# A change to a kernel

A Trainium2 kernel in raw Bass. Each change is traced through the code before it is run; then its result is given, and at the end why.

## The inputs

From the reference program:

~~~python
D_MODEL = 2048
BATCH = 1
SEQ = 256
DEPTH = 1
GMLP_WIDTH = 1024
GMLP_GROUPS = 8
GMLP_GROUP_DIM = GMLP_WIDTH // GMLP_GROUPS
CHUNK = 128
ATTN_HEADS = 8
HEAD_DIM = 128
ATTN_WIDTH = ATTN_HEADS * HEAD_DIM
Q_LORA_RANK = 512
IDX_HEADS = 16
IDX_HEAD_DIM = 64
IDX_ROPE_DIM = 32
INDEX_TOPK = 256
QUERY_BLOCK = 128
ROPE_THETA = 10000.0
FFN_HIDDEN = -(-8 * D_MODEL // (3 * 256)) * 256
N_MOD = 6
NORM_EPS = 1e-6
COL_UV = 0
COL_QLAT = COL_UV + 2 * GMLP_WIDTH
COL_K = COL_QLAT + Q_LORA_RANK
COL_V = COL_K + ATTN_WIDTH
COL_KIDX = COL_V + ATTN_WIDTH
COL_IDXW = COL_KIDX + IDX_HEAD_DIM
COL_GATE = COL_IDXW + IDX_HEADS
IN_COLS = COL_GATE + 2 * D_MODEL
DEPTH_2 = 2
N_A_LAYERS = DEPTH_2 // 2
N_B_LAYERS = DEPTH_2 - N_A_LAYERS
RMS_EPS = 1e-6
E_A = D_MODEL
POOL_WINDOWS = (2, 4, 8, 16)
N_POOL_GROUPS = len(POOL_WINDOWS)
POOL_GROUP_DIM = E_A // N_POOL_GROUPS
HEADS_PER_GROUP = D_MODEL // HEAD_DIM
DILATED_PAIRS = ((128, 1), (512, 4), (2048, 16))
NEG_INF = -1e30
def setup_inputs(seed=0):
    out = dict(first_inputs(seed))
    for name, value in second_inputs(seed + 1).items():
        if name != "x":
            out[name + "_2"] = value
    return out
def setup_inputs(seed=0):
    import zlib
    import numpy as np
    out = dict(_drawn_inputs(seed))
    spreads = {}
    factors = {'gmlp_ln_b': 8.0, 'kidx_ln_b': 5.438, 'norm_kv_2': 3.58, 'norm_b_2': 3.432}
    for name, (base, spread) in spreads.items():
        noise = np.random.default_rng([zlib.crc32(name.encode()), seed]).standard_normal(out[name].shape)
        drawn = base * np.exp(spread * noise) if base else spread * noise
        out[name] = __import__('jax').numpy.asarray(drawn.astype(out[name].dtype))
    for name, factor in factors.items():
        out[name] = (out[name] * factor).astype(out[name].dtype)
    return out
~~~

## The kernel

This version passes the check below. Parts that the changes do not touch are left out, as marked.

~~~python
from contextlib import ExitStack, contextmanager
import numpy as np
import concourse.bass as bass
from concourse import mybir
F32 = mybir.dt.float32
F32R = mybir.dt.float32r
BF16 = mybir.dt.bfloat16
ALU = mybir.AluOpType
ACT = mybir.ActivationFunctionType
AX_X = mybir.AxisListType.X
P = 128
TT = 2
T = TT * P
D = 2048
KD = D // P
N = 512
UNIT = 1024
RING = 4
# ... lines 19 to 23 left out
FFN = 5632
FT = FFN // N
FK = FFN // P
# ... lines 27 to 53 left out
HALF_TILES = KD // 2
# ... lines 55 to 63 left out
MERGE0, OUT0, FFN0 = GATES0 + 64, GATES0 + 96, GATES0 + 128
# ... lines 65 to 69 left out
FFN_MOD = 5
# ... lines 71 to 84 left out
MODS = {unit: 1 for unit in LATE[RING_LATE:]}
LATE_SUMS = [LATE[b * KD + KD - 1] + 3 * half for b in range(LATE_WIDE) for half in range(2)]
TAKES = [unit + 5 for unit in LATE_SUMS]
RING_MODS = START_UNITS + RING_LATE
# ... lines 89 to 91 left out
TILES_BEFORE_MERGE = TILES_BEFORE_GATES + 8
TILES_BEFORE_OUT = TILES_BEFORE_MERGE + 8
# ... lines 94 to 108 left out
class Counts:
    def __init__(self):
        self.n, self.turn, self.steps = {}, None, {}
    def at(self, name, div=1):
# ... lines 113 to 118 left out
    def up(self, name, k=1, div=1):
        self.n[name] = self.n.get(name, 0) + k
        return self.at(name, div)
# ... lines 122 to 125 left out
    def loop(self, engine, turns, **steps):
        first = dict(self.n)
        self.steps = steps
        with engine.Fori(0, turns) as turn:
            self.turn = turn
            yield turn
        self.turn, self.steps = None, {}
        done = {k: v - first.get(k, 0) for k, v in self.n.items() if v != first.get(k, 0)}
        assert done == steps, (done, steps)
        for k, s in steps.items():
            self.n[k] = first.get(k, 0) + turns * s
def two_blocks(nc, x_in, fm_in, row_in, table_in, mask1_in, mask2_in, pool_in, ws_in, kidx_in,
               wa, wb, wc, out):
    with ExitStack() as ctx:
        def sem(name):
            return ctx.enter_context(nc.semaphore(name))
# ... lines 142 to 148 left out
        raw = sb("raw", [P, RING, UNIT])
        hi = sb("hi", [P, RING, UNIT], F32R)
# ... lines 151 to 154 left out
        tok = sb("tok", [P, 2, TT, N])
# ... lines 156 to 179 left out
        sgt = sb("sgt", [P, TT, N])
        h_at = top[0]
        Hh = sb("Hh", [P, KD, T], F32R)
        Hl = sb("Hl", [P, KD, T], F32R)
# ... lines 184 to 233 left out
        hidh = sb("hidh", [P, FK, T], F32R, at=free)
        hidl = sb("hidl", [P, FK, T], F32R, at=free + FK * T * 4)
        macc_end = sb("macc_end", [P, UNIT], at=free + 2 * FK * T * 4)
# ... lines 237 to 248 left out
        sums = [u[:].rearrange("p a (b t) -> p (a b) t", b=2), tok[:, 0].rearrange("p a (b t) -> p (a b) t", b=2)]
# ... lines 250 to 260 left out
        assert max(end1, top[0], free + 2 * FK * T * 4 + UNIT * 4) <= nc.sbuf_usable_end, (
            end1, top[0], free + 2 * FK * T * 4 + UNIT * 4, nc.sbuf_usable_end)
# ... lines 263 to 279 left out
        start_scaled = sem("start_scaled")
        memory_set = sem("memory_set")
        ws_ready = sem("ws_ready")
        unit_split = sem("unit_split")
        hi_ready = sem("hi_ready")
        unit_used = sem("unit_used")
        acc_free = [sem(f"acc_free{i}") for i in range(4)]
        tb_free = [sem(f"tb_free{i}") for i in range(4)]
        tok_ready = sem("tok_ready")
# ... lines 289 to 294 stand in the diff
        uv_summed = sem("uv_summed")
        z_ready = sem("z_ready")
        in_split = sem("in_split")
        in_hi = sem("in_hi")
        in_scaled = sem("in_scaled")
        var_ready = sem("var_ready")
        std_ready = sem("std_ready")
        ssq_ready = sem("ssq_ready")
        rstd_ready = sem("rstd_ready")
# ... lines 304 to 343 left out
        def cols(start, n):
            return bass.ds(start, n) if not isinstance(start, int) else slice(start, start + n)
        def vec(name, k, n=1):
            return fm[:, cols(k + FM[name], n)]
        def late_sums(block):
            if block >= LATE_WIDE - 2:
                return (macc_end, macc_tok)[block % 2][:]
            return macc[:, block % 2, :]
        def part_at(part, tt):
            if part < 2:
                return k_part[:, part, tt, :]
# ... lines 355 to 360 stand in the diff
            sp.dma_start(fm[:], fm_in).then_inc(fm_loaded, 16)
            c = Counts()
            def load(src):
                s = c.slot("unit", RING)
                unit = c.n.get("unit", 0)
                if RING <= unit < RING + FIRST_UNITS:
                    sp.wait_ge(unit_used, unit + 1)
                elif unit >= RING:
                    sp.wait_ge(unit_split, c.at("unit") - (RING - 1))
                sp.dma_start(raw[:, s, 0:src.shape[-1]], src).then_inc(raw_loaded[s], 16)
# ... lines 371 to 387 left out
            def stream(w, first, units):
                turns = (units - first) // RING
                with c.loop(sp, turns, unit=RING) as turn:
                    for j in range(RING):
                        load(w[bass.ds(turn * RING + (first + j), 1)].rearrange("a p n -> (a p) n"))
                for i in range(first + turns * RING, units):
# ... lines 394 to 403 left out
            for unit in range(FIRST_UNITS, FFN0):
# ... lines 405 to 409 left out
            stream(wa, RING_MODS + FFN0, STREAM)
# ... lines 411 to 418 left out
        def _(pool):
# ... lines 420 to 425 left out
            for tt in range(TT):
                ins = pool.tensor_scalar(kn[:, tt, :], kx[:, tt, 0:IDIM], mv[:, tt, 0:1], rstd[:, tt:tt + 1],
                                         ALU.subtract, ALU.mult)
# ... lines 429 to 434 left out
            ih = IROPE // 2
            pool.wait_ge(const_in, 5 * 16)
            pool.wait_ge(kn_step, 3)
            pool.tensor_tensor(kr[:, :, 0:ih], kn[:, :, ih:IROPE], iropeS[:, :, 0:ih], ALU.mult)
            pool.tensor_tensor(kr[:, :, ih:IROPE], kn[:, :, 0:ih], iropeS[:, :, ih:IROPE], ALU.mult)
            pool.tensor_copy(kd[:, :, IROPE:IDIM], kn[:, :, IROPE:IDIM])
            pool.tensor_tensor(kd[:, :, 0:IROPE], kn[:, :, 0:IROPE], iropeC[:], ALU.mult).then_inc(kn_step, 1)
            pool.wait_ge(kn_step, 4)
            pool.tensor_tensor(kd[:, :, 0:IROPE], kd[:, :, 0:IROPE], kr[:], ALU.add).then_inc(kn_step, 1)
# ... lines 444 to 449 stand in the diff
            def split(units, n_wide=UNIT):
                for _ in range(units):
                    n = 4 * 80 if c.n.get("unit", 0) in NARROW else n_wide
                    c.up("raw", MODS.get(c.n.get("unit", 0), 0))
                    r, s = c.slot("raw", RING), c.slot("unit", RING)
                    act.wait_ge(raw_loaded[r], c.at("raw", RING) * 16 + 16)
                    c.up("raw")
                    act.wait_ge(unit_used, c.at("unit") + 1)
                    act.activation(hi[:, s, 0:n], raw[:, r, 0:n], ACT.Copy).then_inc(hi_ready, 1)
                    c.up("unit")
            def split_to(unit, n=UNIT):
                split(unit - c.n.get("unit", 0), n)
            def tile_done(ahead=RING):
                act.wait_ge(unit_used, c.at("unit") + (RING - ahead))
# ... lines 464 to 466 left out
            def take_hi(dst, k, b, gain=None, last=True):
                if gain is None:
                    ins = act.activation(dst[:, cols(k, 2), :], tb[:, b, :].rearrange("p (k t) -> p k t", k=2), ACT.Copy)
                else:
                    for j in range(2):
                        ins = act.activation(dst[:, cols(k + j, 1), :], tb[:, b:b + 1, j * T:(j + 1) * T], ACT.Copy,
# ... lines 473 to 475 left out
            def take_hi_tile(dst, k, gain=None):
                for b in range(2):
                    act.wait_ge(tr_split, c.up("split"))
                    take_hi(dst, k + 2 * b, b, gain and (lambda j, b=b: gain(2 * b + j)))
            def copy_tile(dst, k):
                for b in range(2):
                    act.wait_ge(tr_copy, c.up("copy"))
                    act.activation(dst[:, cols(k + 2 * b, 2), :], tb[:, b, :].rearrange("p (k t) -> p k t", k=2),
                                   ACT.Copy).then_inc(tb_free[b], 1)
            def read_out(dst_of, pair, func=ACT.Copy, scaled=False):
                for tt in range(TT):
                    ins = act.activation(dst_of(tt), acc[:, 2 * pair + tt, :], func,
                                         scale=rstd[:, tt:tt + 1] if scaled else 1.0)
                    ins.then_inc(acc_free[2 * pair + tt], 1)
            def square_tile(pair, col):
                tile_done(3)
                for tt in range(TT):
                    act.activation(junk[:, tt, :], acc[:, 2 * pair + tt, :], ACT.Square,
                                   accum_out=ssqp[:, tt, cols(col, 1)]).then_inc(evac, 1)
# ... lines 495 to 501 left out
            def chunk(i):
                return slice(i * N, (i + 1) * N)
            def store_gate(i):
                act.wait_ge(row_ready, c.up("row"))
                act.activation(gate_row[:], tb[0:KD, 2, 0:P], ACT.Copy).then_inc(row_copied, 1)
# ... lines 507 to 512 left out
            def square_x():
                for i in range(2):
                    n = slice(i * D // 2, (i + 1) * D // 2)
# ... lines 516 to 521 left out
            def put_by(part):
                finished(4 if part == 0 else 2 + 2 * part + 1)
                for tt in range(TT):
                    b = 2 * (part % 2) + tt
                    act.activation(part_at(part, tt), acc[:, b, :], ACT.Copy).then_inc(acc_free[b], 1)
# ... lines 527 to 529 left out
            def scale_first():
# ... lines 531 to 534 left out
                act.activation(Hh[:, 0:2, :], xnT[:, 0:2, :], ACT.Copy).then_inc(in_hi, 1)
# ... lines 536 to 540 left out
            def scale_in(q):
# ... lines 542 to 546 left out
                act.activation(Hh[:, 4 * q:4 * q + 4, :], xnT[:, 4 * q:4 * q + 4, :], ACT.Copy).then_inc(in_hi, 1)
# ... lines 548 to 556 left out
            for n in (slice(0, D // 2), slice(D // 2, D)):
                for tt in range(TT):
                    act.activation(xn[:, tt, n], x[:, tt, n], ACT.Copy, scale=rstd[:, tt:tt + 1]).then_inc(start_normed, 1)
            for k in range(KD // 2):
                act.wait_ge(tr_copy, c.up("copy"))
                act.activation(xnT[:, 2 * k:2 * k + 2, :], tb[:, k % 3, :].rearrange("p (k t) -> p k t", k=2), ACT.Copy)\
# ... lines 563 to 567 left out
            c.up("raw", FIRST_UNITS)
# ... lines 569 to 599 left out
            act.activation(kxT[0:80, :], tb[0:80, 2, 0:T], ACT.Copy).then_inc(tb_free[2], 1)
            split_to(K3B)
            act.wait_ge(tr_copy, c.up("copy"))
            act.activation(kx[:], tb[:, 2, 0:TT * 80].rearrange("p (t n) -> p t n", t=TT), ACT.Copy).then_inc(tb_free[2], 1)
            split_to(K3B + 1)
            take_hi_tile(qlath, 0, lambda j: vec("qlat_g", j))
# ... lines 606 to 620 left out
            act.activation(kT2[0:64, 0, :], tb[0:64, 2, 0:T], ACT.Copy)
            act.activation(kT2[64:128, 1, :], tb[64:128, 2, 0:T], ACT.Copy).then_inc(tb_free[2], 1)
# ... lines 623 to 644 left out
            for upto in range(GATES0 + 10, MERGE0 + 6):
# ... lines 646 to 649 left out
                if since_exp == 0 and 0 <= exp_of < HEADS1:
                    for tt, at in ((0, slice(T, T + P)), (1, slice(0, T))):
# ... lines 652 to 655 left out
                if since_turn == 0 and 0 <= turn_of < HEADS1:
                    act.wait_ge(tr_copy, c.up("copy"))
                    act.activation(pt1[:], tb[:, 1, 0:384], ACT.Copy).then_inc(tb_free[1], 1)
                if 0 <= upto - TURN0 - 4 < 6:
                    act.wait_ge(tr_split, c.up("split"))
                    take_hi(Hh, 2 * (upto - TURN0 - 4), (upto - TURN0) % 2)
                if upto >= MERGE0 + 4:
                    act.wait_ge(tr_split, c.up("split"))
                    take_hi(Hh, 12 + 2 * (upto - MERGE0 - 4), upto % 2)
                if since == 0 and n >= 0:
                    finished(GATES0 + 8 * n + 7)
                    read_out(lambda tt: sg[:, tt, n * N:(n + 1) * N], n % 2, ACT.Sigmoid)
            for j in range(4):
# ... lines 669 to 672 left out
                take_hi_tile(mergedh, j * 4)
# ... lines 674 to 683 left out
            split_to(FFN0)
# ... lines 685 to 699 left out
            finished(FFN0 - 1)
# ... lines 701 to 709 left out
            def take_scaled(k):
                act.wait_ge(tr_split, c.up("split"))
# ... lines 712 to 714 left out
            def scale_x(i):
                for tt in range(TT):
                    ins = act.activation(mix[:, tt, chunk(i)], x[:, tt, chunk(i)], ACT.Copy, scale=rstd2[:, tt:tt + 1])
                ins.then_inc(xs_ready, 1)
            assert c.n["split"] == TURNED_BEFORE_FFN
            act.wait_ge(tr_split, c.up("split"))
            scaled_hi(0, 0, 0).then_inc(first_hi, 1)
            act.wait_ge(tr_split, c.up("split"))
            act.wait_ge(first_scaled, 1)
            scaled_hi(1, 1, 0).then_inc(tr_hi, 1)
            for k in (1, 2):
                take_scaled(k)
            act.wait_ge(half_rstd, c.up("rstd", 2 * TT))
            scale_x(2)
            split(1)
            take_scaled(3)
            split(1)
            scale_x(3)
# ... lines 733 to 752 stand in the diff
                if t == 0:
                    load_root()
                split(1)
            split(FK // 2 - RING)
            base = c.up("base")
            for tt in range(TT):
                if tt == 0:
                    act.wait_ge(half_done, c.up("half"))
                else:
                    tile_done(1)
                act.activation(junk[:, tt, :], acc[:, 2 + tt, :], ACT.Square, accum_out=ssqp[:, tt, 3:4]).then_inc(half_squared, 1)
# ... lines 764 to 767 left out
            def take_pair(k):
                act.wait_ge(tr_split, c.up("split"))
                take_hi(Hh, 2 * k, (k + 1) % 4, lambda j: vec("norm_a", 2 * k + j))
            def square_half(i, tt):
                n = slice(i * D // 2, (i + 1) * D // 2)
# ... lines 773 to 777 left out
            for kt in range(2):
                act.wait_ge(tr_split, c.up("split"))
                act.activation(Hh[:, kt, :], tb[:, kt, 0:T], ACT.Copy, scale=vec("norm_a", kt)).then_inc(first_normed, 1)
# ... lines 781 to 793 left out
            def pooled_group(g, first=8):
                split(first)
                tile_done()
                act.wait_ge(pool_split, g)
                read_out(lambda tt: u[:, tt, :], 0, scaled=True)
                for b in range(2):
                    act.wait_ge(u_turned, c.up("u_turned"))
                    act.activation(uT[:, 2 * b:2 * b + 2, :], tb[:, 2 + b, :].rearrange("p (k t) -> p k t", k=2), ACT.Copy)\
# ... lines 802 to 804 left out
                tile_done()
                read_out(lambda tt: sgt[:, tt, :], 1, ACT.Silu, scaled=True)
                split(4)
                take_hi_tile(zh, g * 4, lambda j: vec("scale_a", g * 4 + j))
            pooled_group(0, 8 + 4 - 9)
            with c.loop(act, 3, unit=20, raw=20, split=2, u_turned=2) as g:
                pooled_group(g + 1)
            c.n["acc0"] = c.n["acc1"] = TILES_BEFORE_OUT_A // 2
            split(1)
            with c.loop(act, 2, unit=16, raw=16, split=4, acc0=1, acc1=1) as i:
                for e in range(2):
                    split(7)
                    n = c.up(f"acc{e}")
                    for tt in range(TT):
                        act.wait_ge(acc_free[2 * e + tt], n + 1)
                        act.activation(x[:, tt, cols((i * 2 + e) * N, N)], tok[:, e, tt, :], ACT.Copy)
                        ins = act.activation(junk[:, tt, :], tok[:, e, tt, :], ACT.Square, accum_out=ssqp[:, tt, cols(i * 2 + e, 1)])
                    ins.then_inc(evac, 1)
                    for b in range(2):
                        act.wait_ge(tr_split, c.up("split"))
# ... lines 825 to 832 left out
            with c.loop(act, 4, unit=16, raw=16, copy=2) as i:
# ... lines 834 to 836 left out
                tile_done()
                read_out(lambda tt: v2[:, tt, cols(i * N, N)], 1, scaled=True)
                split(2)
            def take_queries(n):
                b, g = divmod(n, NG)
                split_to(QUERIES_AT[n] + 5)
                for bank in range(2):
                    act.wait_ge(tr_copy, c.up("copy"))
                    k = 2 * bank * NG + g
                    act.activation(qT2[b % 2][:, k:k + NG + 1:NG, :], tb[:, bank, :].rearrange("p (k t) -> p k t", k=2), ACT.Copy)\
                        .then_inc(tb_free[bank], 1)
            def exponents(head):
                split_to(SCORES_AT[head] + 5)
                for tt, at in ((1, slice(0, NG * T)), (0, slice(NG * T, NG * (T + P)))):
# ... lines 851 to 854 left out
            def take_keys(head):
                split_to(SCORES_AT[head] + 3 + 4)
                act.wait_ge(tr_copy, c.up("copy"))
                act.activation(pt2[:], tb[:, 3, 0:384], ACT.Copy).then_inc(tb_free[3], 1)
            def gate(i):
                split_to(GATE_B + 8 * i + 12)
                tile_done()
                read_out(lambda tt: sgt[:, tt, :], i % 2, ACT.Silu, scaled=True)
            for b in range(HEADS2 // Q_HEADS + 1):
# ... lines 864 to 876 left out
                else:
                    split_to(GATE_TURNED_AT[0] + 4)
                    take_hi_tile(Hh, 0)
# ... lines 880 to 887 left out
                else:
                    split_to(GATE_TURNED_AT[1] + 4)
                    take_hi_tile(Hh, 4)
# ... lines 891 to 898 left out
            take_hi_tile(Hh, 8)
            gate(3)
            take_hi_tile(Hh, 12)
# ... lines 902 to 905 left out
            c.n["acc0"] = c.n["acc1"] = TILES_BEFORE_OUT_B // 2
            for i in range(3):
                split(8)
                n = c.up(f"acc{i % 2}")
                for tt in range(TT):
                    act.wait_ge(acc_free[2 * (i % 2) + tt], n + 1)
# ... lines 912 to 916 left out
            n = c.up("acc1")
            base = c.up("base")
            for tt in range(TT):
                act.wait_ge(acc_free[2 + tt], n + 1)
# ... lines 921 to 930 left out
        def _(dve):
# ... lines 932 to 935 left out
            def split(units, n_wide=UNIT):
                for _ in range(units):
                    n = 4 * 80 if c.n.get("unit", 0) in NARROW else n_wide
                    if c.n.get("unit", 0) in TAKES:
                        add_up_block()
                    for q, kt in START_AT.get(c.n.get("unit", 0), ()):
                        start_unit(q, kt)
                    if c.n.get("unit", 0) in LATE:
                        late_unit(LATE.index(c.n["unit"]))
                    r, s = c.slot("raw", RING), c.slot("unit", RING)
                    dve.wait_ge(hi_ready, c.up("unit"))
                    dve.tensor_tensor(lo[:, s, 0:n], raw[:, r, 0:n], hi[:, s, 0:n].bitcast(F32), ALU.subtract)\
                        .then_inc(unit_split, 1)
                    c.up("raw")
            def split_to(unit, n=UNIT):
                split(unit - c.n.get("unit", 0), n)
            def tile_done(ahead=RING):
                dve.wait_ge(unit_used, c.at("unit") + (RING - ahead))
            def late_unit(i):
# ... lines 955 to 969 left out
                else:
                    s = c.slot("raw", RING)
                    dve.wait_ge(raw_loaded[s], c.at("raw", RING) * 16 + 16)
# ... lines 973 to 1021 left out
            def rotate(pair, dst, heads, dim, half, cos, sin, width=N, src=None):
# ... lines 1023 to 1025 left out
                for tt in range(TT):
# ... lines 1027 to 1034 left out
                    if src is None:
                        ins.then_inc(acc_free[2 * pair + tt], 1)
# ... lines 1037 to 1052 left out
            def take_lo_tile(dst, src_hi, k, gain=None, banks=(0, 1)):
                for i, b in enumerate(banks):
                    dve.wait_ge(tr_hi, c.up("hi"))
                    take_lo(dst, src_hi, k + 2 * i, b, gain and (lambda j, i=i: gain(2 * i + j)))
# ... lines 1057 to 1082 left out
            def start_rows(m):
                half, s = m // HALF_TILES, m % START_SLOTS
                dst = macc[:, 0, half * N:(half + 1) * N]
                first = m == (0, HALF_TILES + 1)[half]
# ... lines 1087 to 1153 left out
            dve.tensor_tensor(Hl[:, 0:2, :], xnT[:, 0:2, :], Hh[:, 0:2, :].bitcast(F32), ALU.subtract).then_inc(in_split, 1)
# ... lines 1155 to 1157 left out
            def add_part(q, part, pair, last):
                dve.wait_ge(unit_used, RING + last + 1)
                for tt in range(TT):
                    dve.wait_ge(acc_free[2 * (part % 2) + tt], part // 2 + 2)
                    dve.tensor_tensor(part_at(part, tt), acc[:, 2 * pair + tt, :], part_at(part, tt), ALU.add)                        .then_inc(acc_free[2 * pair + tt], 1)
# ... lines 1163 to 1185 left out
            for tt in range(TT):
                dve.wait_ge(acc_free[tt], (QUARTERS - 1) * PARTS // 2 + 2)
# ... lines 1188 to 1200 left out
            for tt in range(TT):
                dve.wait_ge(acc_free[tt], (QUARTERS - 1) * PARTS // 2 + 3)
# ... lines 1203 to 1213 left out
            def add_uv(part):
                last = UV3 + 4 * (part - 4) + 1
                add_part(QUARTERS - 1, part, 1, last)
                dve.wait_ge(acc_free[3], TILES_BEFORE_GATES // 2 - 4 + part - 3 + 1)
# ... lines 1218 to 1247 left out
            for tt in range(TT):
                ins = dve.scalar_tensor_tensor(z[:, tt, 0:GW], z[:, tt, 0:GW], mv[:, tt, 0:1], ln_g[:], ALU.subtract, ALU.mult)
# ... lines 1250 to 1254 left out
            def gate_u(first):
                for g in range(first, first + 4):
# ... lines 1257 to 1265 left out
            diagonal = (slice(T, T + P), slice(P, T))
# ... lines 1267 to 1287 left out
            def attended(head):
                dve.wait_ge(o_ready, c.up("o"))
                for tt in range(TT):
                    ins = dve.tensor_scalar(O1[:, tt, cols(head * HD, HD)], tb[:, 2, tt * P:(tt + 1) * P],
# ... lines 1292 to 1307 left out
            for k in range(6):
                split_to(TURN0 + k + 5)
                dve.wait_ge(tr_hi, c.up("hi"))
                take_lo(Hl, Hh, 2 * k, k % 2)
            def merge_a(j):
                split_to(MERGE0 + 8 * j + 7)
                tile_done(3)
                for tt in range(TT):
                    dve.tensor_tensor(tok[:, j % 2, tt, :], acc[:, tt, :], sg[:, tt, cols(j * N, N)], ALU.mult)\
                        .then_inc(acc_free[tt], 1)
            def merge_b(j):
                split_to(MERGE0 + 8 * j + 11)
                tile_done(3)
                for tt in range(TT):
                    dve.tensor_tensor(sgt[:, tt, :], acc[:, 2 + tt, :], sg[:, tt, cols(j * N + D, N)], ALU.mult)\
                        .then_inc(acc_free[2 + tt], 1)
                for tt in range(TT):
                    dve.wait_ge(acc_free[2 + tt], j + (TILES_BEFORE_MERGE // 2 + 2))
                    ins = dve.tensor_tensor(tok[:, j % 2, tt, :], tok[:, j % 2, tt, :], sgt[:, tt, :], ALU.add)
                ins.then_inc(tok_ready, 1)
                split_to(MERGE0 + 8 * j + 14)
                take_lo_tile(mergedl, mergedh, j * 4)
            for k in range(2):
                split_to(MERGE0 + k + 5)
                dve.wait_ge(tr_hi, c.up("hi"))
                take_lo(Hl, Hh, 12 + 2 * k, k)
# ... lines 1334 to 1338 left out
            def gated_tile(dst, gains, pair, col):
                dve.wait_ge(gate_loaded, 16 if gains is gm1 else 32)
                for tt in range(TT):
                    dve.wait_ge(evac, c.up("evac"))
                    dve.tensor_tensor(dst[:, tt, cols(col, N)], acc[:, 2 * pair + tt, :], gains[:, cols(col, N)], ALU.mult)\
                        .then_inc(acc_free[2 * pair + tt], 1)
            def add_normed(src):
                sum_squares()
                rms(D)
                for n in (slice(0, D // 2), slice(D // 2, D)):
# ... lines 1349 to 1354 left out
            split_to(FFN0)
            add_bias(SCALE_F, 2 * KD)
            dve.scalar_tensor_tensor(fA[:], modfm[:, SCALE_F:SCALE_F + KD], 1.0, vec("g_pre_ffn", 0, KD), ALU.add, ALU.mult)
            base_of(slice(0, TT))
            dve.wait_ge(x_loaded, 16)
            c.up("half")
            def add_out(tt):
                dve.wait_ge(half_squared, c.up("squared"))
                dve.tensor_tensor(mix[:, tt, 3 * N:], acc[:, 2 + tt, :], gm1[:, 3 * N:], ALU.mult).then_inc(acc_free[2 + tt], 1)
                half_inverse(rstd, tt)
                dve.wait_ge(acc_free[2 + tt], TILES_BEFORE_OUT // 2 + 3)
# ... lines 1366 to 1373 left out
            def sum_x(tt):
                dve.wait_ge(half_squared, c.up("squared", 4) - 1)
                base_of(slice(tt, tt + 1))
# ... lines 1377 to 1383 left out
            def scaled(kt, b, at, k):
                return dve.tensor_scalar(sgt[:, k % 2, kt % 2 * T:(kt % 2 + 1) * T], tb[:, b, at:at + T], fA[:, kt:kt + 1],
                                         modfm[:, SHIFT_F + kt:SHIFT_F + kt + 1], ALU.mult, ALU.add)
            def split_x(k):
                return dve.tensor_tensor(Hl[:, 2 * k:2 * k + 2, :], sgt[:, k % 2, :].rearrange("p (k t) -> p k t", k=2),
                                         Hh[:, 2 * k:2 * k + 2, :].bitcast(F32), ALU.subtract)
            dve.wait_ge(tr_split, TURNED_BEFORE_FFN + 2)
            scaled(1, 1, 0, 0).then_inc(first_scaled, 1)
            dve.wait_ge(first_hi, 1)
            chain(scaled(0, 0, 0, 0))
            dve.wait_ge(tr_hi, c.up("hi"))
            split_x(0).then_inc(tb_free[0], 1)
            dve.sem_inc(tb_free[1], 1)
            split(1)
            for k in range(1, KD // 2):
                dve.wait_ge(tr_hi, c.up("hi"))
                for j in range(2):
                    ins = scaled(2 * k + j, (k + 1) % 4, j * T, k)
# ... lines 1402 to 1423 stand in the diff
            c.up("half")
            def add_to(tt, n):
                dve.scalar_tensor_tensor(x[:, tt, n], fmix[:, tt, n], rstd[:, tt:tt + 1], x[:, tt, n], ALU.mult, ALU.add)\
                    .then_inc(x3_ready, 1)
            def last_chunk(tt):
                dve.tensor_tensor(fmix[:, tt, 3 * N:], acc[:, 2 + tt, :], gm2[:, 3 * N:], ALU.mult).then_inc(acc_free[2 + tt], 1)
            def take_pair(k):
                dve.wait_ge(tr_hi, c.up("hi"))
                take_lo(Hl, Hh, 2 * k, (k + 1) % 4, lambda j: vec("norm_a", 2 * k + j))
# ... lines 1433 to 1437 left out
            dve.wait_ge(acc_free[2], TILES_BEFORE_DOWN // 2 + 3)
# ... lines 1439 to 1441 left out
            add_to(1, slice(0, 2 * P))
            add_to(1, slice(2 * P, N))
            add_to(1, chunk(1))
            for kt in range(2):
                dve.wait_ge(first_normed, kt + 1)
                dve.scalar_tensor_tensor(Hl[:, kt, :], tb[:, kt, 0:T], vec("norm_a", kt), Hh[:, kt, :].bitcast(F32),
                                         ALU.mult, ALU.subtract).then_inc(tb_free[kt], 1)
# ... lines 1449 to 1452 left out
            dve.wait_ge(acc_free[3], TILES_BEFORE_DOWN // 2 + 3)
# ... lines 1454 to 1461 left out
            def pooled_group(g, first=8):
                window = WINDOWS[g]
                start = c.n["unit"] + first
                def split_one():
                    split(1, N if c.n["unit"] >= start + 4 else UNIT)
                split(first + 1)
# ... lines 1468 to 1481 left out
                dve.tensor_tensor(early, early, uT[:, :, 0:window - 1], ALU.subtract)
                chain(dve.scalar_tensor_tensor(late, late, 1.0 / window, uT[:, :, window - 1:], ALU.mult, ALU.subtract))
                split_one()
                chain(dve.tensor_copy(ph[:], now))
                dve.tensor_tensor(pl[:], now, ph[:].bitcast(F32), ALU.subtract).then_inc(pool_split, 1)
# ... lines 1487 to 1489 left out
                tile_done()
                for tt in range(TT):
                    dve.tensor_tensor(tok[:, 1, tt, :], tb[:, 2 + tt, :], sgt[:, tt, :], ALU.mult).then_inc(tb_free[2 + tt], 1)
                take_lo_tile(zl, zh, g * 4, lambda j: vec("scale_a", g * 4 + j))
# ... lines 1494 to 1497 left out
            with c.loop(dve, 2, unit=16, raw=16, hi=4) as i:
                for e in range(2):
                    split(7)
                    tile_done()
                    t = i * 2 + e
                    for tt in range(TT):
                        dve.tensor_tensor(tok[:, e, tt, :], acc[:, 2 * e + tt, :], x[:, tt, cols(t * N, N)], ALU.add)\
                            .then_inc(acc_free[2 * e + tt], 1)
                    for b in range(2):
                        k = t * 4 + 2 * b
                        dve.wait_ge(tr_hi, c.up("hi"))
                        take_lo(Hl, Hh, k, b, lambda j: vec("norm_kv", k + j), last=False)
# ... lines 1510 to 1521 left out
            with c.loop(dve, 4, unit=16, raw=16, copy=2, chain=2):
                split(5)
                tile_done(3)
                dve.wait_ge(tr_copy, c.at("copy"))
                c.up("copy", 2)
                rotate(0, lambda tt: tok[:, 0, tt, :], 4, HD, HD // 2, ropeC, ropeS)
# ... lines 1528 to 1530 left out
            def turn_queries(n):
# ... lines 1532 to 1534 left out
                rotate(n % 2, lambda tt: tok[:, 0, tt, :], 4, HD, HD // 2, ropeC, ropeS)
            def softmax(head):
# ... lines 1537 to 1539 left out
                masked_scores(att2, (
# ... lines 1541 to 1544 left out
                    ((1, slice(0, S1)), (0, slice(S1, S1 + NG * P))))
# ... lines 1546 to 1554 left out
            def attended(head):
                split_to(SCORES_AT[head] + 4 + 4)
                dve.wait_ge(o_ready, c.up("o"))
                for tt in range(TT):
                    ins = dve.tensor_scalar(O2[:, tt, cols(head * HD, HD)], tb[:, 2, tt * P:(tt + 1) * P], resum[:, tt:tt + 1],
                                            None, ALU.mult)
                ins.then_inc(tb_free[2], 1)
            def gated(i):
                split_to(GATE_B + 8 * i + 12)
                for tt in range(TT):
                    dve.wait_ge(acc_free[2 * (i % 2) + tt], (TILES_BEFORE_OUT_B - 4 + i) // 2 + 2)
                    ins = dve.tensor_tensor(tok[:, 0, tt, :], O2[:, tt, i * N:(i + 1) * N], sgt[:, tt, :], ALU.mult)
                ins.then_inc(tok_ready, 1)
            def gated_lo(i):
                split_to(GATE_TURNED_AT[i] + 5)
                take_lo_tile(Hl, Hh, 4 * i)
# ... lines 1571 to 1605 left out
            for i in range(3):
# ... lines 1607 to 1609 left out
                for tt in range(TT):
                    dve.tensor_tensor(x[:, tt, n], acc[:, 2 * (i % 2) + tt, :], x[:, tt, n], ALU.add)\
                        .then_inc(acc_free[2 * (i % 2) + tt], 1)
                dve.wait_ge(row_loaded, 6 * 16)
                for tt in range(TT):
                    dve.wait_ge(acc_free[2 * (i % 2) + tt], TILES_BEFORE_OUT_B // 2 + i // 2 + 2)
# ... lines 1616 to 1620 left out
            for tt in range(TT):
# ... lines 1622 to 1625 left out
                dve.tensor_tensor(x[:, tt, n], acc[:, 2 + tt, :], x[:, tt, n], ALU.add).then_inc(acc_free[2 + tt], 1)
# ... lines 1627 to 1632 left out
        def _(pe):
# ... lines 1634 to 1638 left out
            for b in range(4):
                pe.sem_inc(acc_free[b], 1)
# ... lines 1641 to 1652 left out
            def open_tile(pair, n=N):
                for tt in range(TT):
                    pe.wait_ge(acc_free[2 * pair + tt], c.at(f"acc{pair}") + 1)
                c.up(f"acc{pair}")
                return lambda tt: acc[:, 2 * pair + tt, 0:n]
            def unit(dst, h, l, k, kts, n, first, last, between=None):
# ... lines 1659 to 1661 left out
                pe.wait_ge(unit_split, c.at("raw"))
# ... lines 1663 to 1665 left out
            def tile(h, l, pair, units, n=N, kts=2, k=0, dst=None, before={}, after={}, between=None):
                if dst is None:
                    dst = open_tile(pair, n)
                for i in range(units):
                    if i in before:
                        before[i]()
                    unit(dst, h, l, k + kts * i, kts, n, i == 0, i == units - 1, between if i == 0 else None)
                    if i in after:
                        after[i]()
# ... lines 1675 to 1699 left out
            def read_out(pair):
                for tt in range(TT):
                    pe.wait_ge(acc_free[2 * pair + tt], c.at(f"acc{pair}") + 1)
            def taken(*banks):
# ... lines 1704 to 1717 left out
            def transpose_tok(slot, done):
                transpose_tile(lambda tt: tok[:, slot, tt, :], done)
            def turned(slot, done=tr_copy):
                pe.wait_ge(tok_ready, c.up("tok"))
# ... lines 1722 to 1735 left out
            def gate_rows_out(i):
                pe.wait_ge(gate_ready, i + 1)
                fill(2)
                pe.transpose(tb[0:KD, 2, 0:P], fG[:], ident[:]).then_inc(row_ready, 1)
# ... lines 1740 to 1779 left out
            def index_unit(q):
# ... lines 1781 to 1783 left out
                pe.wait_ge(unit_split, c.at("raw"))
# ... lines 1785 to 1807 left out
            def unsplit_unit(dst):
                s = c.slot("unit", RING)
                c.up("raw")
                c.up("unit")
                pe.wait_ge(raw_loaded[s], 16)
                for k in range(2):
                    pe.wait_ge(start_scaled, k + 1)
                    for tt in range(TT):
                        mm = pe.matmul(dst(tt), xnT[:, k, tt * P:(tt + 1) * P], raw[:, s, k * N:(k + 1) * N], start=k == 0, stop=False)
# ... lines 1817 to 1826 left out
            for dst in first_parts:
                unit(dst, Hh, Hl, 2, 2, N, False, True)
            for part in range(2, PARTS):
                part_tile(0, part % 2, before={0: lambda: start_sum(1)} if part == PARTS - 1 else {})
            index_unit(0)
            for q in range(1, QUARTERS - 1):
                pe.wait_ge(in_split, q + 2)
                latent(q)
                for part in range(PARTS):
                    part_tile(q, part % 2, before={1: lambda: start_sum(q + 1)} if part == 6 else {})
# ... lines 1837 to 1842 left out
            def latent_turned():
                taken(0, 1)
                transpose_tok(0, tr_split)
# ... lines 1846 to 1851 left out
            def logits(q):
                if q == 0:
                    taken(0, 1, 2)
                if q == IH // 2:
                    taken(0, 1)
# ... lines 1857 to 1865 left out
            part_tile(q3, 0, after={1: index_weights})
            part_tile(q3, 1, after={0: latent_turned})
            part_tile(q3, 0, after={1: lambda: turned(1)})
            part_tile(q3, 1)
            tile(qlath, qlatl, 0, 2)
            part_tile(q3, 1, after={0: lambda: turned(0)})
            def keys_and_queries():
                index_keys()
                turned(1)
            tile(qlath, qlatl, 0, 2, after={0: keys_and_queries})
            part_tile(q3, 1, after={0: lambda: logits(0), 1: lambda: logits(1)})
            def query_turned(slot, q):
                turned(slot)
                logits(q)
            tile(qlath, qlatl, 0, 2, after={0: lambda: query_turned(0, 2), 1: lambda: logits(3)})
            part_tile(q3, 1, after={0: lambda: logits(4), 1: lambda: logits(5)})
            tile(qlath, qlatl, 0, 2, after={0: lambda: query_turned(1, 6), 1: lambda: logits(7)})
            part_tile(q3, 1, after={0: lambda: logits(8), 1: lambda: logits(9)})
            def spatial(first):
                if first == 0:
# ... lines 1886 to 1888 left out
                for g in range(first, first + 4):
# ... lines 1890 to 1907 left out
            def output(head):
                taken(1)
                fill(2)
                vh = lambda tt: v[:, tt, cols(head * HD, HD)]
# ... lines 1912 to 1914 left out
            def after_gate(u):
                if u == GATES0:
                    turned(0)
# ... lines 1918 to 1931 left out
            def turn_y(k):
                if k < 4:
                    src = lambda tt, j: z[:, tt, GW + (2 * k + j) * P:GW + (2 * k + j + 1) * P]
                else:
                    if k % 2 == 0:
                        taken(2)
                    src = lambda tt, j: O1[:, tt, (2 * k - 8 + j) * P:(2 * k - 7 + j) * P]
                transpose_pair(src, k % 2, tr_split)
                split_y.append((tb_free[k % 2], c.at(f"tb{k % 2}") + 1))
            for n in range(HEADS1):
                tile(Hh, Hl, n % 2, 8, after={i: (lambda u=GATES0 + 8 * n + i: after_gate(u)) for i in range(8)})
            def when_split(units):
                return {j: (lambda j=j: pe.wait_ge(*units[j])) for j in range(len(units))}
            split_now = lambda: taken(0, 1)
            tile(Hh, Hl, 0, 4, before=when_split(split_y[0:4]), after={0: lambda: turn_y(6), 1: lambda: turn_y(7)})
            tile(Hh, Hl, 1, 4, k=8, before=when_split(split_y[4:8]))
            for j in range(1, 4):
                tile(Hh, Hl, 0, 4, after={2: lambda: turned((j - 1) % 2, tr_split)})
                tile(Hh, Hl, 1, 4, k=8, after={0: lambda: gate_rows_out(0)} if j == 2 else {})
            hooks = {2: lambda: turned(1, tr_split)}
            for t in range(3):
                tile(mergedh, mergedl, t % 2, 8, before={6: split_now} if t == 0 else {}, after=hooks if t == 0 else {})
            assert LATE_SUMS[2 * (LATE_WIDE - 2) - 1] < FFN0 - RING
            tile_by_halves(mergedh, mergedl, 1, 8)
            read_out(0)
# ... lines 1957 to 1959 left out
            def turn_x(k):
# ... lines 1961 to 1965 left out
                transpose_pair(lambda tt, j: mix[:, tt, (2 * k + j) * P:(2 * k + j + 1) * P], b, tr_split)
                split_by.append((tb_free[b], c.at(f"tb{b}") + 1))
            pe.wait_ge(xn_ready, 3)
            for k in range(2):
                fill(k)
                for tt in range(TT):
                    ins = pe.transpose(tb[:, k, tt * P:(tt + 1) * P], mix[:, tt, k * P:(k + 1) * P], ident[:])
                ins.then_inc(tr_split, 1)
            split_by.append((tb_free[0], c.at("tb0") + 1))
            turn_x(1)
# ... lines 1976 to 2000 stand in the diff
                    tile_by_halves(hidh, hidl, 1, FK // 2)
            pe.wait_ge(mod_taken, c.at("late") + SUMS)
            read_out(0)
            keep_warm(0, 9, hidh, hidl)
            split_by = []
            def turn_x3(k):
                pe.wait_ge(x3_ready, 6 + k // 2)
                b = (k + 1) % 4
                transpose_pair(lambda tt, j: x[:, tt, (2 * k + j) * P:(2 * k + j + 1) * P], b, tr_split)
                split_by.append((tb_free[b], c.at(f"tb{b}") + 1))
            pe.wait_ge(x3_ready, 4 + 1)
            for k in range(2):
# ... lines 2013 to 2015 left out
                ins.then_inc(tr_split, 1)
            split_by.append((tb_free[0], c.at("tb0") + 1))
            second_x3 = tb_free[1], c.at("tb1") + 1
            turn_x3(1)
            turn_x3(2)
            def pooling_group(g, before={}, after={}, between=None):
                def pooled():
                    read_out(0)
# ... lines 2024 to 2029 left out
                tile(Hh, Hl, 0, 8, before=before, after=after, between=between)
                tile(Hh, Hl, 1, 8, after={0: pooled})
                tile(ph, pl, None, 4, kts=1, dst=lambda tt: tb[:, 2 + tt, :], before={0: group_banks})
            def last_group():
                taken(2, 3)
                transpose_tok(1, tr_split)
            pooling_group(0, before={k: (lambda k=k: pe.wait_ge(*split_by[k])) for k in range(KD // 2)},
                          after={k: (lambda k=k: turn_x3(k + 3)) for k in range(KD // 2 - 3)},
                          between=lambda: pe.wait_ge(*second_x3))
            with c.loop(pe, 3, unit=20, raw=20, acc0=1, acc1=1, tb0=1, tb1=1, tb2=2, tb3=2) as g:
                pooling_group(g + 1, after={1: last_group})
            with c.loop(pe, 2, unit=16, raw=16, acc0=1, acc1=1, tb0=2, tb1=2):
                for e in range(2):
                    def last_tile():
                        taken(2, 3)
                        read_out(1 - e)
                        transpose_tok(1 - e, tr_split)
                    tile(zh, zl, e, 8, before={6: split_now}, after={1: last_tile})
            def last_out():
                read_out(1)
                transpose_tok(1, tr_split)
            tile(Hh, Hl, 0, 8, before={6: split_now}, after={1: last_out})
            tile(Hh, Hl, 1, 8, after={1: lambda: turned(0)})
            with c.loop(pe, 3, unit=16, raw=16, acc0=1, acc1=1, tb0=1, tb1=1, tok=1):
                tile(Hh, Hl, 0, 8)
                tile(Hh, Hl, 1, 8, after={1: lambda: turned(0)})
            def turned_queries(n):
                pe.wait_ge(tok_ready, c.up("tok"))
# ... lines 2058 to 2076 left out
            def output(head):
                taken(3)
# ... lines 2079 to 2083 left out
            def attention_after(unit):
# ... lines 2085 to 2095 left out
                if unit in GATE_TURNED_AT:
                    turned(0, tr_split)
            for t in range(Q_TILES + 4):
                tile(hbh, hbl, t % 2, 8, after={i: (lambda u=QB + 8 * t + i: attention_after(u)) for i in range(8)})
            for t in range(4):
                if t == 0:
                    tile(Hh, Hl, 0, 8, before={6: split_now}, after={1: lambda: turned(0, tr_split)})
                elif t < 3:
                    tile(Hh, Hl, t % 2, 8)
                else:
                    tile_by_halves(Hh, Hl, 1, 8)
# ... lines 2107 to 2125 left out
def _layout(a):
# ... lines 2127 to 2174 left out
    stream, at, first = [wmod[0:RING_MODS], wa[0:min(MODS)]], RING_MODS, min(MODS)
    for unit in sorted(MODS):
        stream += [wa[first:unit], wmod[at:at + 1]]
        at, first = at + 1, unit
# ... lines 2179 to 2199 left out
~~~

## The check

Each version is built for the chip and then run in the instruction-level simulator with its race detector on. The run must end, and the outputs must be finite and agree with the reference within bounds. A version can fail by a data race, a semaphore race, a deadlock, NaN or inf, wrong values, a read of memory that it has not written, or a refusal by the build. The simulator fills memory that was never written with NaN and refuses most reads of bytes that still belong to an earlier tile. The race detector takes semaphore waits and drains, with what follows from them, as order. Queue order serves between TensorE's matmuls and transposes, except in the row-tile case below; on another engine it does not order a compute instruction's write after an earlier compute instruction's read, whatever the distance. It also counts as data races, when nothing orders them, two engines on one PSUM bank and 32-partition quadrant, reads included; two matmuls from different row tiles of one tiling mode into one bank and quadrant; and two Pool instructions in which different Q7 cores both read or both write the same 16 partitions, the cores being counted from each operand's start partition. A wait on an engine's compute instruction covers its earlier compute instructions. Most reads of SBUF or PSUM bytes last written under another tensor's name are refused, padding included.

## Change 1, to the kernel above

~~~diff
--- before.py
+++ after.py
@@ -289,6 +289,10 @@
         tr_split = sem("tr_split")
         tr_hi = sem("tr_hi")
         tr_copy = sem("tr_copy")
+        hid_blocks = sem("hid_blocks")
+        hid_turned = sem("hid_turned")
+        hid_hi = sem("hid_hi")
+        hid_split = sem("hid_split")
         u_turned = sem("u_turned")
         u_taken = sem("u_taken")
         pool_split = sem("pool_split")
@@ -355,6 +359,10 @@
             if part < 4:
                 return v[:, tt, (part - 2) * N:(part - 1) * N]
             return z[:, tt, (part - 4) * N:(part - 3) * N]
+        blocks_out = sgt[:].rearrange("p a (j m) -> p (a j) m", j=2)
+        blocks_in = tok[:, 0].rearrange("p a (i m) -> p (a i) m", i=2)
+        def turned_half(tt):
+            return blocks_in[:, :, tt * P:(tt + 1) * P].rearrange("p i (k t) -> p k i t", k=4)
         block = ctx.enter_context(nc.Block())
         @block.sync
         def _(sp):
@@ -444,6 +452,12 @@
             pool.tensor_scalar(kx[:, :, IDIM:], kx[:, :, IDIM:], IDX_SCALE, None, ALU.mult)
             pool.wait_ge(kn_step, 5)
             pool.tensor_copy(kd[:, :, IDIM:], kd[:, :, 0:IDIM]).then_inc(kidx_ready, 1)
+            for n in range(FT):
+                pool.wait_ge(hid_blocks, n + 1)
+                for i in range(4):
+                    for j in range(4):
+                        pool.dma_start(blocks_in[32 * j:32 * j + 32, i, :], blocks_out[32 * i:32 * i + 32, j, :])\
+                            .then_inc(hid_turned, 16)
         @block.scalar
         def _(act):
             c = Counts()
@@ -733,20 +747,29 @@
             for k in range(4, KD // 2):
                 take_scaled(k)
                 split(1)
-            def hidden(n, first=8):
-                split(first)
+            def hidden_hi(n, turned):
+                act.wait_ge(hid_turned, turned)
+                for tt in range(TT):
+                    act.activation(hidh[:, cols(n * 4, 4), tt * P:(tt + 1) * P].rearrange("p k (i t) -> p k i t", i=4),
+                                   turned_half(tt), ACT.Copy).then_inc(hid_hi, 1)
+            def hidden(n, turned):
+                split(16)
+                hidden_hi(n, turned)
                 tile_done()
                 read_out(lambda tt: sgt[:, tt, :], 0, ACT.Silu)
-                split(8)
-                take_hi_tile(hidh, n * 4)
-            hidden(0, FFN0 + 12 - c.n["unit"])
-            for n in range(1, FFN_MOD):
-                hidden(n)
-            with c.loop(act, FT - FFN_MOD, unit=16, raw=16, split=2) as n:
-                hidden(n + FFN_MOD)
+            split_to(FFN0 + 12)
+            tile_done()
+            read_out(lambda tt: sgt[:, tt, :], 0, ACT.Silu)
+            for n in range(FFN_MOD - 1):
+                hidden(n, 256 * (n + 1))
+            with c.loop(act, FT - FFN_MOD, unit=16, raw=16) as n:
+                hidden(n + (FFN_MOD - 1), n * 256 + 256 * FFN_MOD)
+            split(8)
             store_gate(1)
             split(4)
             load_gate(gm2, 1)
+            split(4)
+            hidden_hi(FT - 1, 256 * FT)
             for t in range(3):
                 split(FK // 2 - (5 if t == 0 else 1))
                 square_tile(t % 2, t)
@@ -1402,22 +1425,39 @@
                 chain(ins)
                 split_x(k).then_inc(tb_free[(k + 1) % 4], 1)
                 split(1)
-            def hidden(n, units=16):
-                split(units - 2)
+            def hidden_lo(n, taken):
+                for tt in range(TT):
+                    dve.wait_ge(hid_hi, taken + tt + 1)
+                    at = slice(tt * P, (tt + 1) * P)
+                    four = lambda ap: ap.rearrange("p k (i t) -> p k i t", i=4)
+                    ins = dve.tensor_tensor(four(hidl[:, cols(n * 4, 4), at]), turned_half(tt),
+                                            four(hidh[:, cols(n * 4, 4), at].bitcast(F32)), ALU.subtract)
+                ins.then_inc(hid_split, 1)
+            def hidden(units=6):
+                split(units)
                 tile_done(2)
                 for tt in range(TT):
                     dve.tensor_tensor(tok[:, 0, tt, :], acc[:, 2 + tt, :], sgt[:, tt, :], ALU.mult).then_inc(acc_free[2 + tt], 1)
-                split(2)
-                take_lo_tile(hidl, hidh, n * 4)
-            hidden(0, FFN0 + 20 - c.n["unit"])
+                n = c.up("hidden")
+                for tt in range(TT):
+                    dve.wait_ge(acc_free[2 + tt], n + (TILES_BEFORE_OUT // 2 + 3))
+                for tt in range(TT):
+                    ins = dve.transpose(blocks_out[:, :, tt * P:(tt + 1) * P].rearrange("p j (k t) -> p j k t", k=4),
+                                        tok[:, 0, tt, :].rearrange("p (k j c) -> p j k c", k=4, j=4))
+                ins.then_inc(hid_blocks, 1)
+                split(10)
+            hidden(FFN0 + 18 - c.n["unit"])
             for n in range(1, FFN_MOD):
-                hidden(n)
+                hidden_lo(n - 1, TT * (n - 1))
+                hidden()
             add_bias(GATE_F, KD)
             gated_gain(GATE_F, "g_post_ffn")
-            with c.loop(dve, FT - FFN_MOD, unit=16, raw=16, hi=2) as n:
-                hidden(n + FFN_MOD)
+            with c.loop(dve, FT - FFN_MOD, unit=16, raw=16, hidden=1) as n:
+                hidden_lo(n + (FFN_MOD - 1), n * TT + TT * (FFN_MOD - 1))
+                hidden()
+            hidden_lo(FT - 1, TT * (FT - 1))
             for t in range(3):
-                split(FK // 2 - (t == 0))
+                split(FK // 2 - (9 if t == 0 else 0))
                 gated_tile(fmix, gm2, t % 2, t * N)
             split(FK // 2 - RING + 1)
             base_of(slice(0, TT))
@@ -1976,25 +2016,19 @@
             turn_x(2)
             keep_warm(0, 3, mergedh, mergedl)
             def next_hidden():
-                def hidden():
-                    read_out(1)
-                    transpose_tok(0, tr_split)
-                tile(Hh, Hl, 0, 8, after={1: hidden})
+                tile(Hh, Hl, 0, 8)
                 tile(Hh, Hl, 1, 8)
             tile(Hh, Hl, 0, 8, before={k: (lambda k=k: pe.wait_ge(*split_by[k])) for k in range(KD // 2)},
                  after={k: (lambda k=k: turn_x(k + 3)) for k in range(KD // 2 - 3)})
             tile(Hh, Hl, 1, 8)
             for n in range(FFN_MOD - 1):
                 next_hidden()
-            with c.loop(pe, FT - FFN_MOD, unit=16, raw=16, acc0=1, acc1=1, tb0=1, tb1=1):
+            with c.loop(pe, FT - FFN_MOD, unit=16, raw=16, acc0=1, acc1=1):
                 next_hidden()
-            def last_hidden():
-                read_out(1)
-                transpose_tok(0, tr_split)
-                gate_rows_out(1)
             for t in range(4):
                 if t == 0:
-                    tile(hidh, hidl, 0, FK // 2, before={FK // 2 - 2: split_now}, after={1: last_hidden})
+                    tile(hidh, hidl, 0, FK // 2, before={i: (lambda n=n: pe.wait_ge(hid_split, n)) for i, n in ((0, FT - 1), (FK // 2 - 2, FT))},
+                         after={1: lambda: gate_rows_out(1)})
                 elif t < 3:
                     tile(hidh, hidl, t % 2, FK // 2)
                 else:
~~~

### Trace

1. The diff, in order.
 - Semaphores `hid_blocks`, `hid_turned`, `hid_hi` and `hid_split` are added.
 - Views `blocks_out` (over `sgt`), `blocks_in` (over `tok[:, 0]`) and `turned_half` are added.
 - Pool: 11 batches of 16 DMAs, `blocks_out` to `blocks_in`, each `.then_inc(hid_turned, 16)`.
 - ACT: `hidden_hi` writes `hidh` from `turned_half`. The split counts around the FFN tiles change.
 - DVE: `hidden_lo` writes `hidl`, `hidden` gains two block transposes, the split counts change, and the t == 0 split becomes `FK // 2 - 9`.
 - PE: the `tok` transposes go. Waits on `hid_split` are added before the down tiles, and the loop steps lose tb0 and tb1.

2. Index mapping. The transpose puts `tok[32i+t, tt, 128k+32j+c]` at `blocks_out[32i+c, j, 128tt+32k+t]`. The DMA moves it to `blocks_in[32j+c, i, 128tt+32k+t]`. `turned_half(tt)` reads it as (k, i, t), and it lands in `hidh[32j+c, 4n+k, 128tt+32i+t]`. Feature 32j+c of tile k and token 32i+t are right. The views merge as `sums` already does: row 256, four rows.

3. Does the transpose overwrite `sgt` while the product still reads it? The product increments `acc_free[2+tt]`, and both tt are waited for first. The out phase waits for TILES_BEFORE_OUT // 2 + 3, so the first FFN product brings the count to +4. `c.up` returns the value after the increment, so n = 1 gives the same +4. A middle trip, loop turn 0, uses 6 and the last uses 11, one per tile. Closed.

4. Can the DMA overwrite `tok` before the transpose has read it? Pool waits for `hid_blocks >= n + 1`, incremented by the second transpose and covering the first. ACT then waits for 256(n+1), all 16 x 16 increments. The static calls use 256 to 1024, loop turn 0 uses 1280, turn 5 uses 2560, and the tail uses 2816. No later batch can fill a count, because batch n+1 needs a product that follows `hid_hi` of batch n. The Trainium skill's warning about DMAs sharing a semaphore concerns partial totals; these waits take full ones.

5. Is the next write of `tok` ordered after `hidden_lo` read it on the same DVE? `hidden_lo(0)` stands after 28 FFN units are split. Six more splits follow, then `tile_done(2)` at 34, which asks for 32 units used. Units 28 to 31 need `unit_split` increments issued after `hidden_lo`, so PE's `unit_used` carries the order back. ACT's read of `tok` is covered by `hid_hi`. ACT's next write of `sgt` follows its wait on `hid_turned`. These accesses are ordered.

6. Operand legality. `tensor_tensor` has three free dims (k, i, t), and the Trainium skill's page on DVE operands lists three 3-D patterns for it. The transpose works on 32-element runs from SBUF to SBUF, within the skill's 32x32 block rule. Whether the builder takes two outer dims is not printed. Pool touches SBUF only.

7. Unit counts relative to FFN0. `unit_used` runs RING = 4 ahead of the units used, since ACT waits for unit + 1 before reusing a slot and `add_part` waits for `RING + last + 1`. `tile_done(a)` at position u therefore asks for u - a units used.
 - ACT before the change: 12, plus 8 = 20, plus 10 x 16 = 180, `store_gate`, plus 4 = 184, `load_gate`. At t == 0, `split(22 - 5)` gives 201, and `square_tile` asks for 198 = 176 + 22 used, exactly the end of the first down tile.
 - DVE before: 20 + 160 = 180, then `split(22 - 1)` = 201, then `gated_tile` waits for `evac`.

8. ACT after the change: `split_to(FFN0 + 12)`, four calls of 16 = 76, six loop turns of 16 = 172, `split(8)` = 180, `store_gate(1)`, `split(4)` = 184, `load_gate`, the added `split(4)` = 188, `hidden_hi(10)`. The next line is still `split(FK // 2 - (5 if t == 0 else 1))`, 17 more, giving 205. The added four units are not taken off it.

9. DVE after the change: 18 + 10 = 28, four trips of 16 = 92, six of 16 = 188, `hidden_lo(10)`, then `split(22 - 9)` = 201. DVE corrected its own shift of 8 and stands where it stood before, at 201, when it reaches `gated_tile` and `dve.wait_ge(evac, c.up("evac"))`.

10. Does the ACT excess of four only delay it? `square_tile(0, 0)` begins with `tile_done(3)`, `wait_ge(unit_used, c.at("unit") + 1)`. At 205 that asks for 202 used. Unit index 201 needs `pe.wait_ge(unit_split, ...)` to see 202 splits. DVE has split 201 and now waits for `evac`, which only the `Square` activations behind ACT's `tile_done` increment for this tile. ACT's own splits go through, since unit index 204 needs 201 used. ACT then waits for unit 201 from PE, PE for DVE's split of it, and DVE for ACT's `evac`. The cycle closes.

11. Could omitted lines supply the slack? `store_gate` and `load_gate` are called the same number of times as before, so the shift of +4 stands whatever they contain. The old position had to be at least 201 for `tile_done(3)` to cover the down tile, so the new one is at least 205, asking for 202 against DVE's 201.

12. Is an earlier stop possible? The tail `hidden_hi(10)` at 188 needs the last product, which DVE does at 178, then the transpose and DMAs; ACT's 188 is within reach. PE's `before` at unit 0 of the down tiles asks for `hid_split >= 10`, given by DVE at 172, before it. At FK // 2 - 2 = 20, unit 196, PE asks for 11, given by DVE at 188. PE uses unit 188 only after DVE splits it. These progress.

13. The data paths hold on the printed lines: the mapping is right and the accesses are ordered. The riskiest of these, the reuse of `tok[:, 0]`, closes through `unit_used`. The count in step 10 does not close and is met on every schedule at the first down tile. The forecast is a hang there; the smaller doubt is a builder refusal of the multi-dim transpose.

Verdict before the run: it deadlocks (chance of passing: 4 in 100).

### Result

The version deadlocked.

~~~text
DeadlockException: Deadlock detected!
simulate(): machine quiescent with 58 timeline(s) still parked — deadlock:
  core 0 I-13735: parked on SemWait { wait: SyncWait { sync_type: semaphore, id: 130, ant_name: Some("unit_split"), wait_mode: sem_ge_imm, wait_value: Some(446), wait_reg: None }, receive_overhead_ns: 29 }
  core 0 I-1
~~~

## Trying a fix

Step 10 found this cycle from step 8's count. The printed wait for `unit_split` at 446 is likely PE's wait in `unit`; the left-out value of `FFN0` prevents matching 446 to step 10's relative 202, and the message is cut after "I-1". The line at fault is ACT's added `split(4)` before the last `hidden_hi`, which the t == 0 subtraction does not take back. A repair must bring ACT to 201 there.

~~~diff
--- before.py
+++ after.py
@@ -772,5 +772,5 @@
             hidden_hi(FT - 1, 256 * FT)
             for t in range(3):
-                split(FK // 2 - (5 if t == 0 else 1))
+                split(FK // 2 - (9 if t == 0 else 1))
                 square_tile(t % 2, t)
                 if t == 0:
~~~

ACT now stands at 188 + 13 = 201 before `square_tile(0, 0)`, whose `tile_done(3)` asks for 198 used units. DVE has split 201, so PE can finish the first down tile and `evac` can rise. The later counts return to their old positions. The remaining risk is a fault that the hang hid: the order around `blocks_in`, a race, or wrong values from the block transposes. The printed waits appear to close these, and the build evidently accepted the views. Chance of passing: 80 in 100.

The patched version passed the check.

The pass confirms that taking the added four units off ACT's t == 0 `split` cures the deadlock; no second fault shows, and the version was not run on a chip. It adds no wait and gives up no part of the change. "A repair must bring ACT to 201 there" is too narrow: `tile_done(3)` asks for the position less 3, so by this tile's count 201 to 204 lie between 198 and 201 used units.

## Why change 1 failed

The rule is that a wait must not ask for more units than the other engines can finish before they block on what follows that wait. It comes from the code's own semaphore arithmetic, and the Trainium skill's page on debugging hangs names unsatisfiable waits as a cause. Before the change, only the count 184 + 17 = 201 protected these lines. The cycle depends on no simulator timing: a chip would hang too (not run).

The trace in hindsight. Steps 8 to 10 decided it, and their counts hold on recounting, as do 2816 for the last `hid_turned` wait and 172 and 188 for DVE's `hid_split` increments. The doubt in step 6, whether the builder takes the transpose with two outer dims, is settled by the runs: the failing version built and the patched version passed. That pass also supports the mapping in step 2 and the buffer ordering in steps 3 to 5 for the simulator and its race detector; it settles nothing about the chip. Step 7 inferred the lead of RING in `unit_used` from waits, since PE's opening lines are left out. The trace named no second fault.

To carry over. When a change moves `split` units across a point on one engine, recount that engine's position at the next `tile_done`, and check that the units it asks for do not exceed what the other splitting engine has issued before it blocks on the result.
